# A change to a kernel

A Trainium2 kernel in raw Bass. Each change is traced through the code before it is run; then its result is given, and at the end why.

## The inputs

From the reference program:

~~~python
D_MODEL = 1024
BATCH = 1
SEQ = 256
DEPTH = 2
GRID_W = 64
CTX_LEN = 256
N_MIXERS = 2
HEAD_DIM = 64
DA_HEADS = D_MODEL // (2 * HEAD_DIM)
NA_HEADS = D_MODEL // HEAD_DIM
NA_WIN_ROWS = 8
NA_WIN_COLS = 16
D_FF = ((8 * D_MODEL + 3 * 256 - 1) // (3 * 256)) * 256
ROPE_THETA = 10000.0
Q_BLOCK = 128
EPS = 1e-6
DEPTH_2 = 1
D_CONV = D_MODEL
CONV_WIDTH = 3
MLA_HEADS = 8
QK_NOPE = 128
QK_ROPE = 64
V_HEAD = 128
Q_LORA = 256
KV_LORA = 128
MEM_LEN = 256
MEM_HEADS = 4
MEM_HEAD_DIM = D_MODEL // MEM_HEADS
N_EXPERTS = 16
EXPERT_FF = 1024
CAPACITY_FACTOR = 2
IN_COLS = 3 * D_CONV + Q_LORA + KV_LORA + QK_ROPE + 2 * D_MODEL
_drawn_inputs = setup_inputs
def setup_inputs(seed=0):
    out = dict(first_inputs(seed))
    for name, value in second_inputs(seed + 1).items():
        if name != "x":
            out[name + "_2"] = value
    return out
def setup_inputs(seed=0):
    import zlib
    import numpy as np
    out = dict(_drawn_inputs(seed))
    spreads = {}
    factors = {'norm_mix': 2.88,
     'da_lambda_q1': 4.303,
     'da_lambda_k1': 8.0,
     'da_subln': 3.575,
     'na_rpb': 8.0,
     'norm_mix_g_2': 2.962,
     'conv_b_2': 5.307,
     'q_norm_g_2': 8.0,
     'kv_norm_g_2': 8.0,
     'b_gate_2': 5.979,
     'norm_mem_g_2': 8.0,
     'norm_memkv_g_2': 8.0,
     'norm_moe_g_2': 3.894,
     'norm_final_g_2': 2.828}
    for name, (base, spread) in spreads.items():
        noise = np.random.default_rng([zlib.crc32(name.encode()), seed]).standard_normal(out[name].shape)
        drawn = base * np.exp(spread * noise) if base else spread * noise
        out[name] = __import__('jax').numpy.asarray(drawn.astype(out[name].dtype))
    for name, factor in factors.items():
        out[name] = (out[name] * factor).astype(out[name].dtype)
    return out
~~~

## The kernel

This version passes the check below. Parts that the changes do not touch are left out, as marked.

~~~python
from contextlib import ExitStack
import numpy as np
import concourse.bass as bass
from concourse import mybir
F32 = mybir.dt.float32
I32 = mybir.dt.int32
U32 = mybir.dt.uint32
ALU = mybir.AluOpType
ACT = mybir.ActivationFunctionType
AX = mybir.AxisListType
P = 128
D = 1024
KC = D // P
CTX = 256
LAT = 256
TOK = CTX + LAT
# ... lines 17 to 20 left out
HD = 64
# ... lines 22 to 29 left out
SLOTS = 8
UNIT = KC * P
EARLY = 12
WIDE = FC // 2 * P
_COLS = [("mix0", 8), ("mix1", 8), ("ffn0", 8), ("ffn1", 8), ("final", 8), ("mix2", 8), ("mem", 8), ("memkv", 8),
# ... lines 35 to 41 left out
_CONST = [("ident", 128), ("ones", 128), ("rot_a", 128), ("rot_b", 128), ("cos", LAT), ("sin", LAT), ("mask", GRID_W), ("inv", 3 * 32), ("token", 2), ("halves", 2)]
CONST, _n = {}, 0
for _name, _w in _CONST:
    CONST[_name] = (_n, _n + _w)
    _n += _w
# ... lines 47 to 55 stand in the diff
            return "used", self.u0 + (c + 1) * self.units // self.chunks
        cs, us = self.share
        if us and c % cs == cs - 1:
            return "used", self.u0 + (c // cs + 1) * us
        return "chunk", self.k0 + (c - c // cs if us else c) + 1
def plan():
# ... lines 62 to 75 stand in the diff
        *ada(1, 1),
        Stage("q1", ("wqkv1", 0), 8, 8, "A"), Stage("k1", ("wqkv1", 8), 8, 8, "A"),
        Stage("v1", ("wqkv1", 16), 8, 8, "A", share=(4, 4)),
        Stage("wo1", ("wo1", 0), 8, 8, "D"),
        *ada(1, 2),
        Stage("gu1", ("gu1", 0), 2 * FC, 2 * FC, "AD"), Stage("down1", ("down1", 0), 16, 8, "D", WIDE),
        Stage("win", ("win", 0), 27, 27, "A"), Stage("wing", ("win", 27), 16, 16, "A"),
        Stage("winr", ("win", 43), 1, 1, "A"),
        Stage("uq", ("uq", 0), 3, 12, "A", share=(4, 1)), Stage("uk", ("ukv", 0), 1, 8, "A", share=(8, 1)),
        Stage("uv", ("ukv", 1), 1, 4, "A", share=(4, 1)),
        Stage("conv", ("conv_out", 0), 8, 8, "D"), Stage("mla", ("mla_out", 0), 8, 8, "D"),
        Stage("mix", ("mix_out", 0), 8, 8, "D"),
        Stage("memq", ("memq", 0), 8, 8, "A"), Stage("memo", ("memo", 0), 8, 8, "D"),
        Stage("experts", None, 0, 0, "D"),
    ]
    Stage.readers.clear()
    unit = chunk = a = d = k = 0
    for s in stages:
        s.u0, s.c0, s.a0, s.d0, s.k0 = unit, chunk, a, d, k
        for c in range(s.chunks):
            by = s.owner[c % len(s.owner)]
            Stage.readers.append((by, (a if by == "A" else d) + c // len(s.owner) + 1))
        unit += s.units
        chunk += s.chunks
        a += {"A": s.chunks, "D": 0, "AD": s.chunks // 2}[s.owner]
        d += {"D": s.chunks, "A": 0, "AD": s.chunks // 2}[s.owner]
# ... lines 102 to 105 left out
class Steps:
    def __init__(self, eng, sem):
        self.eng, self.sem, self.n = eng, sem, 0
# ... lines 109 to 112 left out
def diffusion_moe_kernel(nc, t, out, stop=None):
    st = plan()
    ctx = ExitStack()
    with ctx:
# ... lines 117 to 120 left out
        ring = sb("ring", [P, SLOTS, WIDE])
# ... lines 122 to 125 left out
        work = sb("work", [P, 6144])
# ... lines 127 to 129 left out
        scond = sb("scond", [P, KC, 32])
# ... lines 131 to 137 left out
        ps = ctx.enter_context(nc.psum_tensor("ps", [P, 8, 512], F32))
# ... lines 139 to 141 left out
        def col(name, k=0, n=1):
            a = COL[name][0] + k
            return cols[:, a:a + n]
        ident, ones = const("ident"), const("ones")
        thirty = sb("thirty", [P, 1])
# ... lines 147 to 152 stand in the diff
        hid = big[:, 0:FC * TOK].rearrange("p (k t) -> p k t", k=FC)
        stats = work[:, 4608:5120]
        stats2 = work[:, 5120:6144].rearrange("p (b t) -> p b t", b=2)
        silu_out = work[:, 5120:6144].rearrange("p (b t) -> p b t", b=2)
        ropet = work[:, 0:2048].rearrange("p (b c t) -> p b c t", b=4, c=2)
# ... lines 158 to 162 left out
        memk = aux[:, 8192:10240].rearrange("p (c t) -> p c t", c=8)
        memv = aux[:, 10240:12288].rearrange("p (k d) -> p k d", k=2)
        x2 = xn[:, :, 0:LAT]
        h2 = hT[:, :, lat]
        memT = big[:, 0:KC * LAT].rearrange("p (k t) -> p k t", k=KC)
        sq_heads = aux[:, 0:KC * TOK].rearrange("p (k t) -> p k t", k=KC)
        E = work[:, 0:3072].rearrange("p (b c n) -> p b c n", b=3, c=2)
        PT = work[:, 3072:5120].rearrange("p (b n) -> p b n", b=4)
# ... lines 171 to 202 left out
        s_chunk = sem("chunk_computed")
        s_freeA = sem("chunk_read_by_scalar")
        s_freeD = sem("chunk_read_by_vector")
        s_grow = sem("final_weight_loaded")
        s_acopy = sem("group_sums_in_sbuf")
        s_part = sem("group_sums")
# ... lines 209 to 215 left out
        s_bc = sem("rstd_broadcast")
# ... lines 217 to 262 left out
        for n, (name, src, dst, nk, T, g, inv, m) in enumerate(norms):
# ... lines 264 to 267 left out
        MODS = [(0, 0), (0, 3), (1, 0), (1, 3)]
        def da_jobs():
            for h in range(8):
                for q in (0, 2, 1, 3):
                    n = CTX if q < 2 else TOK
                    yield dict(
# ... lines 274 to 279 left out
                        first=q == 0, evac=xn[:, h, :] if q == 3 else None, out=(0, P, TOK))
        def na_jobs():
            for h in range(HEADS):
                o, c = 64 * (h % 2), h // 2
                yield dict(
# ... lines 285 to 290 left out
                    first=h % 2 == 0, evac=xn[:, c, 0:LAT] if h % 2 else None, out=(0, P, LAT))
        def mla_jobs():
            for h in range(MLA_H):
                o = 64 * (h % 2)
                yield dict(
# ... lines 296 to 301 left out
                    first=True, evac=x2[:, h, :], out=(0, P, LAT))
        def mem_jobs():
            for h in range(MEM_H):
                yield dict(
# ... lines 306 to 311 left out
                    first=True, evac=x2[:, 2 * h:2 * h + 2, :], out=(0, P, 2 * LAT))
# ... lines 313 to 327 left out
        def _(sp):
            sp.dma_start(memT, t["memT"]).then_inc(s_mem, 16)
# ... lines 330 to 332 left out
            def stream(src, u0, off, n, width):
                full = n // SLOTS if n > 3 * SLOTS and u0 >= SLOTS else 0
                def load(i, j):
                    s = (u0 + j) % SLOTS
                    if u0 + j >= SLOTS or not isinstance(i, int):
                        sp.wait_ge(s_used, i * SLOTS + (u0 + j - SLOTS + 1))
                    sp.dma_start(ring[:, s, 0:width], src[i * SLOTS + (off + j)]).then_inc(s_land[s], 16)
                if full:
                    with sp.Fori(0, full) as i:
                        for j in range(SLOTS):
                            load(i, j)
                for j in range(full * SLOTS, n):
                    load(0, j)
            for s in st.values():
                if s.name == "memo":
# ... lines 348 to 354 stand in the diff
                    sp.dma_start(hT[:, :, lat], t["xT"]).then_inc(s_x, 16)
            u0 = st["experts"].u0
            def pair_units(i, base, pair, first):
                for part, name in enumerate(("gate", "up", "down")):
                    for j in range(16):
                        n = 16 * part + j
                        if n < first:
                            continue
                        sp.wait_ge(s_used, i * 48 + (base + n - SLOTS + 1))
                        sp.dma_start(ring[:, (base + n) % SLOTS, 0:UNIT],
                                     t[name][i * 16 + (16 * pair + KC * (j % 2) + j // 2)])\
                          .then_inc(s_land[(base + n) % SLOTS], 16)
            pair_units(0, u0 - EARLY, 0, EARLY)
            with sp.Fori(0, NE // 2 - 1) as i:
                pair_units(i, u0 - EARLY + 48, 1, 0)
# ... lines 370 to 374 left out
        def _(pool):
# ... lines 376 to 378 left out
            pool.wait_ge(s_acopy, NORM["sub"]["n"] + 1)
# ... lines 380 to 399 left out
            pool.dma_start(grow, bass.AP(t["final2"].tensor, 0, [[0, P], [1, D]])).then_inc(s_grow, 16)
        @block.tensor
        def _(pe):
            def landed(u0, i, j, per=SLOTS):
                pe.wait_ge(s_land[(u0 + j) % SLOTS], i * (16 * per // SLOTS) + 16 * ((u0 + j) // SLOTS + 1))
            def slot(u0, j):
                return (u0 + j) % SLOTS
            def banks_read(s):
                if s.a0:
                    pe.wait_ge(s_freeA, s.a0)
                if s.d0:
                    pe.wait_ge(s_freeD, s.d0)
            def bank_free(s, i, c, per=0):
                if isinstance(i, int):
                    if s.c0 + c >= 4:
                        by, n = Stage.readers[s.c0 + c - 4]
                        pe.wait_ge(s_freeA if by == "A" else s_freeD, n)
                elif s.owner == "AD":
                    base, sm = (s.a0, s_freeA) if c % 2 == 0 else (s.d0, s_freeD)
                    pe.wait_ge(sm, i * (per // 2) + (base + c // 2 - 2 + 1))
                elif s.owner == "A":
                    pe.wait_ge(s_freeA, i * per + (s.a0 + c - 3))
                else:
                    pe.wait_ge(s_freeD, i * per + (s.d0 + c - 3))
            def bank(s, c):
                return (s.c0 + c) % 4
            def computed(s, c, mm):
                if s.raises(c)[0] == "used":
                    mm.then_inc(s_used, s.share[1])
                else:
                    mm.then_inc(s_chunk, 1)
            def rows(s, rhs, T, nk=KC, per_chunk=1, ready=None):
# ... lines 432 to 438 stand in the diff
                    for k in range(kper):
                        kk = part * kper + k
                        if ready and j < per_chunk:
                            pe.wait_ge(ready[0], ready[1] + kk)
# ... lines 443 to 448 stand in the diff
                    if rest < 4:
                        banks_read(s)
# ... lines 451 to 467 stand in the diff
                s = st[f"turn{l}{g}"]
                pe.wait_ge(s_freeA, s.a0)
                bank_free(s, 0, 0)
                for c in range(4):
                    mm = pe.transpose(ps[:, bank(s, 0), c * P:(c + 1) * P], stats[:, c * P:(c + 1) * P], ident)
                computed(s, 0, mm)
            def tokens(s, lhs, ntile, after=None):
                c = 0
                for g in range(s.units // 4):
                    for j in range(4):
                        landed(s.u0, 0, 4 * g + j)
                    s0 = slot(s.u0, 4 * g)
                    for q in range(ntile):
                        bank_free(s, 0, c)
                        for k in range(KC):
                            mm = pe.matmul(ps[:, bank(s, c), 0:512], lhs(k, q),
                                           ring[:, s0:s0 + 4, k * P:(k + 1) * P], start=k == 0, stop=k == KC - 1)
                        computed(s, c, mm)
                        if after:
                            after(c)
                        c += 1
            def norm_sums(name):
                N = NORM[name]
                nk = N["nk"]
                inv = const("inv")[:, 32 * N["inv"]:32 * N["inv"] + 32]
                for k in range(nk):
                    o = 32 * (k % 4)
                    pe.wait_ge(s_sqA, N["n0"] + k + 1)
                    if name == "sub":
                        mm = pe.matmul(ps[o:o + 32, 5 + k // 4, :], inv, sq_heads[:, k, :], start=True, stop=True)
                    else:
                        mm = pe.matmul(ps[o:o + 32, 5, 0:N["T"]], inv, sq[:, k, 0:N["T"]], start=k < 4,
                                       stop=k + 4 >= nk)
                mm.then_inc(s_part, 1)
            def norm_stat(name):
                N = NORM[name]
                nt = N["T"] // P
                pe.wait_ge(s_acopy, N["n"] + 1)
                if name == "sub":
                    for b in range(2):
                        for q in range(nt):
                            mm = pe.transpose(ps[:, 4 + 3 * b, q * P:(q + 1) * P], stats2[:, b, q * P:(q + 1) * P],
                                              ident)
                else:
                    g = 32 * min(N["nk"], 4)
                    for q in range(nt):
                        mm = pe.matmul(ps[:, 4, q:q + 1], stats[0:g, q * P:(q + 1) * P], thirty[0:g, :], start=True,
                                       stop=True)
                mm.then_inc(s_stat, 1)
            def norm_whole(name):
                norm_sums(name)
                norm_stat(name)
                norm_bc(name)
            def norm_beside(name, l, g, turn_first=False):
                ada(l, g, 0, 8)
                norm_sums(name)
                ada(l, g, 8, 12)
                norm_stat(name)
                ada(l, g, 12, 16)
                if turn_first:
                    ada_turn(l, g)
                norm_bc(name)
                if not turn_first:
                    ada_turn(l, g)
# ... lines 532 to 542 stand in the diff
                def scores(j):
                    J, bf = jobs[j], j % 2
                    if j >= 2:
                        pe.wait_ge(s_exp, j - 1)
                    for p in range(2):
                        for n, (l, r, o, w) in enumerate(J["scores"][p]):
# ... lines 549 to 551 left out
                def turn(j):
                    J, bf = jobs[j], j % 3
                    pe.wait_ge(s_prob, j + 1)
                    for g, blocks in enumerate(J["groups"]):
# ... lines 556 to 558 left out
                        for n, (p, k) in enumerate(blocks):
                            src = E[:, bf, p or 0, k * P:(k + 1) * P]
                            mm = pe.transpose(ps[:, G % 2, n * P:(n + 1) * P], src, ident)
                        mm.then_inc(s_pt, 1)
                def values(j):
                    J = jobs[j]
                    if J["first"] and J["o"] >= 2:
                        pe.wait_ge(s_osb, J["o"] - 1)
                    for g, mms in enumerate(J["pv"]):
                        G = J["g0"] + g
                        pe.wait_ge(s_ptsb, G + 1)
                        for o, m, c, v, r, w, first, last in mms:
                            mm = pe.matmul(ps[o:o + m, 2 + J["o"] % 2, c:c + w], v, PT[:, G % 4, r:r + w],
                                           start=first, stop=last)
                        mm.then_inc(s_pv, 1)
                for i in range(a, b + 3):
# ... lines 575 to 578 left out
                    if a <= i - 3 < b:
                        values(i - 3)
            def all_read(s):
                if s.a1:
                    pe.wait_ge(s_freeA, s.a1)
                if s.d1:
                    pe.wait_ge(s_freeD, s.d1)
# ... lines 586 to 589 left out
                    mm = pe.matmul(ps[:, 4 + c % 4, n * LAT:(n + 1) * LAT], rot, a, start=True, stop=True)
                mm.then_inc(s_rope, 1)
            def heads_read(name):
                pe.wait_ge(s_osb, JOBS[name][3])
            pe.wait_ge(s_small, 48)
# ... lines 595 to 617 stand in the diff
            norm_beside("sub", 0, 2)
            rows(st["wo0"], lambda k: xn[:, k, :], TOK, ready=(s_nD, NORM["sub"]["n0"] + 1))
            norm_beside("n1", 1, 0)
            rows(st["gu0"], lambda k: xn[:, k, :], TOK, ready=(s_nA, NORM["n1"]["a0"] + 1))
            rows(st["down0"], lambda k: hid[:, k, :], TOK, nk=FC, per_chunk=2, ready=(s_freeD, st["gu0"].d0 + 1))
# ... lines 623 to 625 left out
            tokens(st["v1"], lambda k, q: xn[:, k, q * P:(q + 1) * P], 4)
            all_read(st["v1"])
# ... lines 628 to 633 left out
            rows(st["down1"], lambda k: hid[:, k, 0:LAT], LAT, nk=FC, per_chunk=2, ready=(s_freeD, st["gu1"].d0 + 1))
            norm_whole("nfm")
            rows(st["win"], lambda k: x2[:, k, :], LAT, ready=(s_nD, NORM["nfm"]["n0"] + 1))
            rows(st["wing"], lambda k: x2[:, k, :], LAT)
            rows(st["winr"], lambda k: x2[:, k, :], LAT)
            norm_sums("nq")
            norm_stat("nq")
            norm_bc("nq")
# ... lines 642 to 719 left out
            u0 = st["experts"].u0
            def product(i, base, part, lhs, ahead):
                for j in range(16):
                    k, e = j // 2, j % 2
                    n = 16 * part + j
                    if n < ahead:
                        src = early[:, n, :]
                    else:
                        pe.wait_ge(s_land[(base + n) % SLOTS], i * 96 + 16 * ((base + n) // SLOTS + 1))
                        src = ring[:, (base + n) % SLOTS, :]
# ... lines 730 to 763 left out
            pair_steps(0, 0, u0 - EARLY, EARLY)
            with pe.Fori(0, NE // 2 - 1) as i:
                pair_steps(i, 1, u0 - EARLY + 48, 0)
        def chunk_ready(eng, s, i, c, per=0):
            which, n = s.raises(c)
            eng.wait_ge(s_used if which == "used" else s_chunk, i * (per * s.units // s.chunks) + n)
        def square_inputs(name, k):
# ... lines 771 to 773 left out
            return {"nmem": (s_mem, 16), "n0": (s_x, 32), "sub": (s_osb, k + 1), "nq": (s_freeA, st["winr"].a1),
                    "nkv": (s_freeA, st["winr"].a1)}[name]
        @block.scalar
        def _(act):
            steps = Steps(act, c_act)
            def squares(name, only=None):
                N = NORM[name]
                dst, T = (sq_heads, TOK) if name == "sub" else (sq, N["src"].shape[-1])
                if N["n"] and not only:
                    act.wait_ge(s_part, N["n"])
                for k in range(N["nk"]) if only is None else (only,):
                    act.wait_ge(*square_inputs(name, k))
                    ins = act.activation(dst[:, k, 0:T], N["src"][:, k, :], ACT.Square)
                    if name == "nfm":
                        ins = act.activation(dst[:, k, T:2 * T], N["src"][:, k, :], ACT.Square, scale=col("final", k))
                    ins.then_inc(s_sqA, 1)
            def group_sums(name):
                N = NORM[name]
                act.wait_ge(s_part, N["n"] + 1)
                if name == "sub":
                    act.activation(stats2, ps[:, 5:7, :], ACT.Copy).then_inc(s_acopy, 1)
# ... lines 795 to 804 stand in the diff
                for k in range(KC):
                    act.wait_ge(s_nD, N["n0"] + k + 1)
                    if N["T"] == TOK:
                        act.activation(xn[:, k, 0:CTX], xn[:, k, 0:CTX], ACT.Identity,
                                       bias=mod[:, l, 8 * part + k, 0:1])
                        dst = xn[:, k, lat]
# ... lines 811 to 818 stand in the diff
                    if bias_col is not None:
                        act.activation(d, src, func, bias=bias_col(c)).then_inc(s_freeA, 1)
                    else:
                        act.activation(d, src, func, scale=scale).then_inc(s_freeA, 1)
            def silu(s, T):
                def one(i, m):
# ... lines 825 to 827 left out
                    act.activation(silu_out[:, m % 2, 0:T], ps[:, (s.c0 + 2 * m) % 4, 0:T],
                                   ACT.Silu).then_inc(s_freeA, 1)
# ... lines 830 to 834 left out
            def exps(j):
# ... lines 836 to 839 left out
                for p in range(2):
                    mm = act.activation(E[:, j % 3, p, 0:J["n"]], ps[:, 4 + 2 * bf + p, 0:J["n"]], ACT.Exp,
                                        bias=anm[:, 2 * bf + p:2 * bf + p + 1], scale=J["scale"],
                                        accum_out=asum[:, 2 * bf + p:2 * bf + p + 1])
                mm.then_inc(s_exp, 1)
            def turned(j):
                J = jobs[j]
                for g, blocks in enumerate(J["groups"]):
# ... lines 848 to 851 left out
                    act.activation(PT[:, G % 4, 0:w], ps[:, G % 2, 0:w], ACT.Copy).then_inc(s_ptsb, 1)
            def attention(name):
                a, b, _, _ = JOBS[name]
                for i in range(a, b + 2):
# ... lines 856 to 859 left out
                    if name == "da" and i - 4 >= a and jobs[i - 4]["evac"] is not None:
                        squares("sub", jobs[i - 4]["o"])
                if name == "da":
                    for h in range(jobs[b - 3]["o"], jobs[b - 1]["o"] + 1):
                        squares("sub", h)
            squares("nmem")
            act.wait_ge(s_small, 48)
# ... lines 867 to 886 stand in the diff
            squares("n1")
            group_sums("n1")
            ada_rows(1, 0)
            shift("n1")
            silu(st["gu0"], TOK)
            squares("n2")
            group_sums("n2")
            ada_rows(1, 1)
            shift("n2")
            copy_out(st["q1"], lambda c: qk[:, c, lat], scale=0.125)
            copy_out(st["k1"], lambda c: qk[:, 8 + c, :])
            copy_out(st["v1"], lambda c: vv[:, c % 4, (c // 4) * 512:(c // 4 + 1) * 512])
            attention("na")
            squares("n3")
            group_sums("n3")
            ada_rows(1, 2)
            shift("n3")
            silu(st["gu1"], LAT)
            squares("nfm")
            group_sums("nfm")
            s = st["win"]
            rest = s.units % SLOTS
            for c in range(rest):
                chunk_ready(act, s, 0, c)
                act.activation(u[:, c, :], ps[:, (s.c0 + c) % 4, 0:LAT], ACT.Copy).then_inc(s_freeA, 1)
            with act.Fori(0, s.units // SLOTS) as i:
                for c in range(rest, rest + SLOTS):
                    chunk_ready(act, s, i, c, SLOTS)
                    act.activation(big[:, bass.ds(i * (SLOTS * LAT) + c * LAT, LAT)], ps[:, (s.c0 + c) % 4, 0:LAT],
                                   ACT.Copy).then_inc(s_freeA, 1)
# ... lines 917 to 943 left out
            act.activation(xg[:, :, 0:P], ps[:, 2:4, :].rearrange("p a (k n) -> p (a k) n", k=4),
                           ACT.Copy).then_inc(s_moeA, 1)
            act.wait_ge(s_moe, 6)
            for h in range(2):
                act.activation(gT[:, 4 * h:4 * h + 4, :].rearrange("p (a g) t -> p a (g t)", a=2),
                               ps[:, 4 + 2 * h:6 + 2 * h, :], ACT.Copy).then_inc(s_moeA, 1)
            u0 = st["experts"].u0
            def pair_steps(i, pair, base):
                act.wait_ge(s_used, i * 48 + (base + 16))
                act.activation(sg, ps[:, 4, :], ACT.Silu).then_inc(s_sg, 1)
                if isinstance(i, int):
                    for k in range(KC):
                        act.wait_ge(s_moe, 7 + k)
                        act.activation(xg[:, k, P:512], ps[:, 6 + k % 2, P:512], ACT.Copy).then_inc(s_moeA, 1)
                act.wait_ge(s_hturn, i + (pair + 1))
                act.activation(hTe, ps[:, 6, :].rearrange("p (c n) -> p c n", c=4), ACT.Copy).then_inc(s_hT, 1)
                act.wait_ge(s_used, i * 48 + (base + 48))
                act.activation(ye, ps[:, 7, :], ACT.Copy).then_inc(s_ye, 1)
# ... lines 962 to 969 left out
        def _(dve):
# ... lines 971 to 974 left out
            def newton(v, y, z):
                link(dve.tensor_scalar(y.bitcast(I32), v.bitcast(I32), -0.5, float(0x5F3759DF), ALU.mult, ALU.add))
                for _ in range(3):
# ... lines 978 to 980 left out
            def rstd(name, n):
                dve.wait_ge(s_stat, NORM[name]["n"] + 1)
                v = var[:, 0:n]
                if name == "sub":
                    for b in range(2):
                        ins = dve.tensor_scalar(
                            v[:, 16 * b:16 * b + 16].rearrange("p (j q) -> p q j", j=4),
                            ps[:, 4 + 3 * b, :].rearrange("p (q j r) -> p q j r", q=4, j=4)[:, :, :, 0], EPS, None,
                            ALU.add)
                    link(ins)
                else:
# ... lines 992 to 1002 stand in the diff
                return ps[:, 6 + diags[0] % 2, 0:nt * P]
            def broadcast(r, nt):
                diagonal(r, nt)
                return spread_row(nt)
            def norm(name):
                nt = NORM[name]["T"] // P
                rstd(name, nt)
                scale(name, broadcast(rs[:, 0:nt], nt))
            def scale(name, bc):
                N = NORM[name]
                for k in range(N["nk"]):
                    src, dst = N["src"][:, k, :], N["dst"][:, k, :]
                    if N["m"] is None:
                        ins = dve.scalar_tensor_tensor(dst, src, col(N["g"], k), bc, ALU.mult, ALU.mult)
                    elif N["T"] == TOK:
                        for c, sl in enumerate((slice(0, CTX), lat)):
                            ins = dve.scalar_tensor_tensor(dst[:, sl], src[:, sl], gain[:, N["m"], k, c:c + 1],
                                                           bc[:, sl], ALU.mult, ALU.mult)
                    else:
                        ins = dve.scalar_tensor_tensor(dst, src, gain[:, N["m"], k, 1:2], bc, ALU.mult, ALU.mult)
                    ins.then_inc(s_nD, 1)
# ... lines 1024 to 1031 stand in the diff
                chunk_ready(dve, s, 0, 0)
                src = ps[:, s.c0 % 4, :].rearrange("p (c j r) -> p j c r", c=4, j=4)
                for o in range(2):
                    ins = dve.tensor_tensor(mod[:, l, 16 * g:16 * g + 16, o].rearrange("p (j c) -> p j c", j=4),
                                            src[:, :, :, o],
                                            col("ada_b", 48 * l + 16 * g, 16).rearrange("p (j c) -> p j c", j=4),
                                            ALU.add)
                ins.then_inc(s_freeD, 1)
            def gains(m, after, g):
                l, part = MODS[m]
                dve.wait_ge(s_freeD, after.d1)
                dve.scalar_tensor_tensor(gain[:, m, :, :], mod[:, l, 8 * (part + 1):8 * (part + 2), :], 1.0,
                                         col(g, 0, 8).unsqueeze(2).to_broadcast([P, 8, 2]), ALU.add,
                                         ALU.mult).then_inc(s_gain, 1)
            def gated_add(s, l, part, T):
                for c in range(KC):
                    chunk_ready(dve, s, 0, c)
                    b = (s.c0 + c) % 4
                    if T == TOK:
                        dve.scalar_tensor_tensor(hT[:, c, 0:CTX], ps[:, b, 0:CTX], mod[:, l, 8 * part + c, 0:1],
                                                 hT[:, c, 0:CTX], ALU.mult, ALU.add)
                    dve.scalar_tensor_tensor(hT[:, c, lat], ps[:, b, T - LAT:T], mod[:, l, 8 * part + c, 1:2],
# ... lines 1054 to 1059 left out
            def products(s, T):
                def one(i, m):
                    chunk_ready(dve, s, i, 2 * m + 1, 8)
                    dve.wait_ge(s_freeA, i * 4 + (s.a0 + m + 1))
                    dve.tensor_tensor(big[:, bass.ds(i * (4 * TOK) + m * TOK, T)], silu_out[:, m % 2, 0:T],
                                      ps[:, (s.c0 + 2 * m + 1) % 4, 0:T], ALU.mult).then_inc(s_freeD, 1)
# ... lines 1066 to 1079 left out
            def maxima(j):
# ... lines 1081 to 1084 left out
                dve.tensor_scalar(anm[:, 2 * bf:2 * bf + 2], m, -J["scale"], None, ALU.mult).then_inc(s_max, 1)
# ... lines 1086 to 1099 left out
            def outs(j):
                J = jobs[j]
# ... lines 1102 to 1104 left out
                src = ps[:, 2 + J["o"] % 2, 0:J["out"][2]]
                if len(J["evac"].shape) == 3:
                    src = src.rearrange("p (a t) -> p a t", a=2)
                dve.tensor_copy(J["evac"], src).then_inc(s_osb, 1)
            def attention(name):
                a, b, _, _ = JOBS[name]
# ... lines 1111 to 1117 left out
            dve.memset(thirty[:, :], 1.0 / 32)
            dve.memset(scond[:, :, :], 0.0).then_inc(s_scond, 1)
            dve.wait_ge(s_lamin, 16)
            for a in range(2):
                link(dve.tensor_tensor(small[:, 128:192], lamv[:, 2 * a, :], lamv[:, 2 * a + 1, :], ALU.mult))
                ins = dve.tensor_reduce(lams[:, a:a + 1], small[:, 128:192], AX.X, ALU.add)
                if a == 0:
# ... lines 1125 to 1141 stand in the diff
            gains(1, st["turn02"], "ffn0")
            gated_add(st["wo0"], 0, 2, TOK)
            norm("n1")
            ada(1, 0)
            gains(2, st["turn10"], "mix1")
            products(st["gu0"], TOK)
            gated_add(st["down0"], 0, 5, TOK)
            norm("n2")
            ada(1, 1)
            attention("na")
            gated_add(st["wo1"], 1, 2, LAT)
            rstd("n3", 2)
            diagonal(rs[:, 0:2], 2)
            ada(1, 2)
            gains(3, st["turn12"], "ffn1")
            dve.wait_ge(s_gain, 5)
            scale("n3", spread_row(2))
# ... lines 1159 to 1162 left out
            newton(var[:, 0:2], rs[:, 0:2], tmp[:, 0:2])
            link(dve.tensor_tensor(var[:, 2:4], rs[:, 0:2], rs[:, 0:2], ALU.mult))
# ... lines 1165 to 1170 left out
            bc = spread_row(4)
# ... lines 1172 to 1243 left out
            u0 = st["experts"].u0
# ... lines 1245 to 1270 left out
def _rope_tables(seq, first):
    f = np.float32
    if first:
        half = HD // 2
# ... lines 1275 to 1358 left out
    for n, src in (("conv_out", "w_conv_out_2"), ("mla_out", "w_mla_out_2"), ("mix_out", "w_mix_out_2"),
                   ("memq", "w_mem_q_2"), ("memkv", "w_mem_kv_2"), ("memo", "w_mem_out_2")):
        arrays[n] = _blocks(a[src][0])
    for n, src in (("gate", "w_exp_gate_2"), ("up", "w_exp_up_2"), ("down", "w_exp_down_2")):
# ... lines 1363 to 1371 left out
~~~

## The check

Each version is built for the chip and then run in the instruction-level simulator with its race detector on. The run must end, and the outputs must be finite and agree with the reference within bounds. A version can fail by a data race, a semaphore race, a deadlock, NaN or inf, wrong values, a read of memory that it has not written, or a refusal by the build. The simulator fills memory that was never written with NaN and refuses most reads of bytes that still belong to an earlier tile.

## Change 1, to the kernel above

~~~diff
--- before.py
+++ after.py
@@ -47,9 +47,10 @@
 NCONST = _n
 class Stage:
     readers = []
-    def __init__(self, name, weights, units, chunks, owner, width=UNIT, share=None):
+    def __init__(self, name, weights, units, chunks, owner, width=UNIT, share=None, beside=None):
         self.name, self.weights, self.units, self.chunks, self.owner, self.width = (
             name, weights, units, chunks, owner, width)
+        self.beside = beside
         self.share = share
     def raises(self, c):
         if self.share is None:
@@ -62,14 +63,17 @@
     def ada(l, g):
         return [Stage(f"ada{l}{g}", (f"ada{l}", 16 * g), 16, 1, "A"),
                 Stage(f"turn{l}{g}", None, 0, 1, "D", share=(1, 0))]
+    def beside(l, g):
+        return [Stage(f"ada{l}{g}", None, 0, 1, "A")]
     stages = [
-        Stage("memk", ("memkv", 0), 8, 8, "A"),
-        Stage("memva", ("memkv", 8), 4, 2, "A", share=(2, 4)),
-        *ada(0, 0),
-        Stage("memvb", ("memkv", 12), 4, 2, "A", share=(2, 4)),
-        Stage("q0", ("wqkv0", 0), 8, 8, "A"), Stage("k0", ("wqkv0", 8), 8, 8, "A"),
+        Stage("memk", ("memkv", 0), 24, 8, "A", beside=(0, 0)), *beside(0, 0),
+        Stage("turn00", None, 0, 1, "D", share=(1, 0)),
+        Stage("memv", ("memkv", 8), 8, 4, "A", share=(2, 4)),
+        Stage("q0", ("wqkv0", 0), 24, 8, "A", beside=(0, 1)), *beside(0, 1),
+        Stage("k0", ("wqkv0", 8), 8, 8, "A"),
+        Stage("turn01", None, 0, 1, "D", share=(1, 0)),
         Stage("v0", ("wqkv0", 16), 8, 8, "A", share=(4, 4)),
-        *ada(0, 1), *ada(0, 2),
+        *ada(0, 2),
         Stage("wo0", ("wo0", 0), 8, 8, "D"),
         *ada(1, 0),
         Stage("gu0", ("gu0", 0), 2 * FC, 2 * FC, "AD"), Stage("down0", ("down0", 0), 16, 8, "D", WIDE),
@@ -147,6 +151,7 @@
         lat = slice(CTX, TOK)
         sq = work[:, 0:KC * TOK].rearrange("p (k t) -> p k t", k=KC)
         diag = work[:, 4096:4608].rearrange("p (a b) -> p a b", b=P)
+        diag2 = work[:, 5120:5632].rearrange("p (a b) -> p a b", b=P)
         var, rs, tmp = small[:, 0:32], small[:, 32:64], small[:, 64:96]
         qk = big[:, 0:16 * TOK].rearrange("p (c t) -> p c t", c=16)
         vv = big[:, 8192:12288].rearrange("p (k d) -> p k d", k=4)
@@ -348,7 +353,12 @@
                     sp.wait_ge(s_used, st["mix"].u0 + 8)
                     for j in range(EARLY):
                         sp.dma_start(early[:, j, :], t["gate"][KC * (j % 2) + j // 2]).then_inc(s_early, 16)
-                if s.units:
+                if s.beside:
+                    l, g = s.beside
+                    for j in range(s.units // 3):
+                        stream(t[s.weights[0]], s.u0 + 3 * j, s.weights[1] + j, 1, s.width)
+                        stream(t[f"ada{l}"], s.u0 + 3 * j + 1, 16 * g + 2 * j, 2, UNIT)
+                elif s.units:
                     stream(t[s.weights[0]], s.u0, s.weights[1], s.units, s.width)
                 if s.name == "memk":
                     sp.dma_start(hT[:, :, 0:CTX], t["ctxT"]).then_inc(s_x, 16)
@@ -432,7 +442,7 @@
                 kper = nk // per_chunk
                 rest = s.units % SLOTS if s.units > 3 * SLOTS else s.units
                 def unit(i, j):
-                    c, part = j // per_chunk, j % per_chunk
+                    c, part = (j // 3, 0) if s.beside else (j // per_chunk, j % per_chunk)
                     landed(s.u0, i, j)
                     if part == 0:
                         bank_free(s, i, c, SLOTS // per_chunk)
@@ -443,6 +453,11 @@
                         mm = pe.matmul(ps[:, bank(s, c), 0:T], ring[:, slot(s.u0, j), k * P:(k + 1) * P], rhs(kk),
                                        start=kk == 0, stop=kk == nk - 1)
                     mm.then_inc(s_used, 1)
+                if s.beside:
+                    for j in range(s.chunks):
+                        unit(0, 3 * j)
+                        ada(*s.beside, 2 * j, 2 * j + 2, s)
+                    return
                 for j in range(rest):
                     unit(0, j)
                 if s.units > rest:
@@ -451,17 +466,19 @@
                     with pe.Fori(0, (s.units - rest) // SLOTS) as i:
                         for j in range(SLOTS):
                             unit(i, rest + j)
-            def ada(l, g, a=0, b=16):
+            def ada(l, g, a=0, b=16, host=None):
                 s = st[f"ada{l}{g}"]
-                if a == 0:
+                if a == 0 and not host:
                     bank_free(s, 0, 0)
                 for j in range(a, b):
                     k, part = j // 2, j % 2
-                    landed(s.u0, 0, j)
+                    n = 3 * k + 1 + part if host else j
+                    first = host.u0 if host else s.u0
+                    landed(first, 0, n)
                     for half in range(2):
                         o = 64 * part + 32 * half
-                        mm = pe.matmul(ps[o:o + 32, bank(s, 0), :], scond[:, k, :],
-                                       ring[:, slot(s.u0, j), half * 512:(half + 1) * 512], start=k == 0,
+                        mm = pe.matmul(ps[o:o + 32, 7 if host else bank(s, 0), :], scond[:, k, :],
+                                       ring[:, slot(first, n), half * 512:(half + 1) * 512], start=k == 0,
                                        stop=k == KC - 1)
                     mm.then_inc(s_used, 1)
             def ada_turn(l, g):
@@ -532,11 +549,11 @@
             diags = [0]
             def norm_bc(name):
                 N = NORM[name]
-                for _ in range(KC if name == "sub" else 1):
+                for h in range(KC if name == "sub" else 1):
                     diags[0] += 1
                     b = 6 + diags[0] % 2
                     pe.wait_ge(s_diag, diags[0])
-                    pe.matmul(ps[:, b, 0:N["T"]], ones, diag[:, 0:N["T"] // P, :], start=True,
+                    pe.matmul(ps[:, b, 0:N["T"]], ones, (diag, diag2)[h % 2][:, 0:N["T"] // P, :], start=True,
                               stop=True).then_inc(s_bc, 1)
             def attention(name):
                 a, b, _, _ = JOBS[name]
@@ -595,23 +612,24 @@
             pe.wait_ge(s_scond, 2)
             norm_whole("nmem")
             rows(st["memk"], lambda k: memT[:, k, :], LAT, ready=(s_nD, NORM["nmem"]["n0"] + 1))
-            norm_sums("n0")
-            tokens(st["memva"], lambda k, q: memT[:, k, q * P:(q + 1) * P], 2)
-            norm_stat("n0")
-            ada(0, 0)
-            norm_bc("n0")
-            ada_turn(0, 0)
-            tokens(st["memvb"], lambda k, q: memT[:, k, q * P:(q + 1) * P], 2)
+            def norm_tokens(c):
+                if c == 0:
+                    ada_turn(0, 0)
+                    norm_sums("n0")
+                elif c == 1:
+                    norm_stat("n0")
+                elif c == 2:
+                    norm_bc("n0")
+            tokens(st["memv"], lambda k, q: memT[:, k, q * P:(q + 1) * P], 2, norm_tokens)
             rows(st["q0"], lambda k: xn[:, k, :], TOK, ready=(s_nA, NORM["n0"]["a0"] + 1))
             rows(st["k0"], lambda k: xn[:, k, :], TOK)
+            ada_turn(0, 1)
             def rotate_two(c):
                 if c == 0:
                     pe.wait_ge(s_freeA, st["k0"].a1)
                 rotate(c, [qk[:, 2 * c, lat], qk[:, 2 * c + 1, lat]], const("rot_a"))
             tokens(st["v0"], lambda k, q: xn[:, k, q * P:(q + 1) * P], 4, rotate_two)
-            ada(0, 1)
-            ada_turn(0, 1)
-            all_read(st["turn01"])
+            all_read(st["v0"])
             pe.wait_ge(s_ropeD, 8)
             attention("da")
             heads_read("da")
@@ -795,10 +813,10 @@
                 else:
                     g = 32 * min(N["nk"], 4)
                     act.activation(stats[0:g, 0:N["T"]], ps[0:g, 5, 0:N["T"]], ACT.Copy).then_inc(s_acopy, 1)
-            def ada_rows(l, g):
+            def ada_rows(l, g, bank=None):
                 s = st[f"ada{l}{g}"]
                 chunk_ready(act, s, 0, 0)
-                act.activation(stats, ps[:, s.c0 % 4, :], ACT.Copy).then_inc(s_freeA, 1)
+                act.activation(stats, ps[:, bank or s.c0 % 4, :], ACT.Copy).then_inc(s_freeA, 1)
             def shift(name):
                 N = NORM[name]
                 l, part = MODS[N["m"]]
@@ -811,8 +829,8 @@
                     else:
                         dst = xn[:, k, 0:LAT]
                     act.activation(dst, dst, ACT.Identity, bias=mod[:, l, 8 * part + k, 1:2]).then_inc(s_nA, 1)
-            def copy_out(s, dst, T=None, scale=1.0, func=ACT.Copy, bias_col=None):
-                for c in range(s.chunks):
+            def copy_out(s, dst, scale=1.0, func=ACT.Copy, bias_col=None, only=None):
+                for c in only or range(s.chunks):
                     chunk_ready(act, s, 0, c)
                     d = dst(c)
                     src = ps[:, (s.c0 + c) % 4, 0:d.shape[-1]]
@@ -867,20 +885,23 @@
             act.wait_ge(s_scond, 1)
             act.activation(scond[:, :, 0:2], cond[:, :, :], ACT.Silu).then_inc(s_scond, 1)
             group_sums("nmem")
-            squares("n0")
-            copy_out(st["memk"], lambda c: memk[:, c, :])
-            group_sums("n0")
-            copy_out(st["memva"], lambda c: memv[:, c % 2, 0:512])
-            ada_rows(0, 0)
             act.wait_ge(s_gain, 1)
             act.activation(lams[:, 2:4], lams[:, 0:2], ACT.Exp).then_inc(s_lamex, 1)
+            copy_out(st["memk"], lambda c: memk[:, c, :])
+            ada_rows(0, 0, bank=7)
+            squares("n0")
+            def values(*only):
+                copy_out(st["memv"], lambda c: memv[:, c % 2, (c // 2) * 512:(c // 2 + 1) * 512], only=only)
+            values(0)
+            group_sums("n0")
+            values(1, 2)
             act.wait_ge(s_gain, 2)
             shift("n0")
-            copy_out(st["memvb"], lambda c: memv[:, c % 2, 512:1024])
+            values(3)
             copy_out(st["q0"], lambda c: qk[:, c, :], scale=0.125)
+            ada_rows(0, 1, bank=7)
             copy_out(st["k0"], lambda c: qk[:, 8 + c, :])
             copy_out(st["v0"], lambda c: vv[:, c % 4, (c // 4) * 512:(c // 4 + 1) * 512])
-            ada_rows(0, 1)
             attention("da")
             group_sums("sub")
             ada_rows(0, 2)
@@ -992,11 +1013,11 @@
                     link(dve.tensor_scalar(v, ps[:, 4, 0:n], EPS, None, ALU.add))
                 newton(v, rs[:, 0:n], tmp[:, 0:n])
             diags = [0]
-            def diagonal(r, nt):
-                if diags[0]:
-                    dve.wait_ge(s_bc, diags[0])
+            def diagonal(r, nt, buffer=diag, between=0):
+                if diags[0] > between:
+                    dve.wait_ge(s_bc, diags[0] - between)
                 diags[0] += 1
-                dve.tensor_tensor(diag[:, 0:nt, :], ident.unsqueeze(1).to_broadcast([P, nt, P]),
+                dve.tensor_tensor(buffer[:, 0:nt, :], ident.unsqueeze(1).to_broadcast([P, nt, P]),
                                   r.unsqueeze(2).to_broadcast([P, nt, P]), ALU.mult).then_inc(s_diag, 1)
             def spread_row(nt):
                 dve.wait_ge(s_bc, diags[0])
@@ -1024,8 +1045,12 @@
             def head_norms():
                 rstd("sub", 32)
                 link(dve.tensor_scalar(gsub, col("subln"), 1.0 - LAM_INIT, None, ALU.mult))
+                diagonal(rs[:, 0:4], 4)
                 for h in range(KC):
-                    bc = broadcast(rs[:, 4 * h:4 * h + 4], 4)
+                    bc = ps[:, 6 + diags[0] % 2, :]
+                    dve.wait_ge(s_bc, diags[0])
+                    if h + 1 < KC:
+                        diagonal(rs[:, 4 * h + 4:4 * h + 8], 4, (diag, diag2)[(h + 1) % 2], 1)
                     dve.scalar_tensor_tensor(xn[:, h, :], xn[:, h, :], gsub, bc, ALU.mult, ALU.mult).then_inc(s_nD, 1)
             def ada(l, g):
                 s = st[f"turn{l}{g}"]
@@ -1125,17 +1150,15 @@
                     link(ins)
             ins.then_inc(s_gain, 1)
             norm("nmem")
-            rstd("n0", 4)
-            bc = broadcast(rs[:, 0:4], 4)
             ada(0, 0)
             gains(0, st["turn00"], "mix0")
             dve.wait_ge(s_lamex, 1)
             link(dve.tensor_tensor(lams[:, 4:5], lams[:, 3:4], lams[:, 2:3], ALU.subtract))
             link(dve.tensor_scalar(neg_lam, lams[:, 4:5], -LAM_INIT, None, ALU.add))
             dve.wait_ge(s_gain, 2)
-            scale("n0", bc)
+            norm("n0")
+            ada(0, 1)
             rope(0, [qk[:, 2 * c:2 * c + 2, lat] for c in range(8)], const("cos"), const("sin"))
-            ada(0, 1)
             attention("da")
             head_norms()
             ada(0, 2)
~~~

### Trace

1. Hunks in order.
 - `Stage` gains a `beside` attribute.
 - `plan()` gives `memk` and `q0` 24 units each. `ada00` and `ada01` have zero units. `turn00` stands before a merged `memv`, and `turn01` stands after `k0`.
 - `diag2` is added at work columns 5120:5632.
 - The sync queue interleaves one weight unit with two modulation units.
 - `rows` runs a product unit and then two `ada` units, with `ada` accumulating in PSUM bank 7.
 - `norm_bc` alternates `diag` and `diag2`.
 - PE's opening is reordered: `ada_turn(0, 0)`, `norm_sums`, `norm_stat` and `norm_bc` for n0 become callbacks inside `tokens(st["memv"])`.
 - `ada_rows` takes a bank and `copy_out` takes `only`. The scalar order is changed to match.
 - `diagonal` gets a buffer and a lag, and `head_norms` runs one diagonal ahead.
 - DVE runs `ada(0, 0)` before n0, and `ada(0, 1)` before rope.

2. Chunk numbering. memk is 0..7, ada00 8, turn00 9, memv 10..13, q0 14..21, ada01 22, k0 23..30, turn01 31, v0 32..39. Reader counts: memk A1..8, ada00 A9, turn00 D1, memv A10..13, q0 A14..21, ada01 A22, k0 A23..30, turn01 D2, v0 A31..38. The scalar program frees memk (8), ada_rows (9), values 0 (10), values 1,2 (12), value 3 (13), q0 (21), ada_rows (22), k0 (30), v0 (38). The counts agree.

3. Does a chunk of memk become ready at the right count? With `share` None, `raises(c)` gives `self.u0 + (c + 1) * self.units // self.chunks`, which is 3(c+1). Product c is unit 3c, so s_used is 3c+1 after it and 3c+3 after its two ada units. At c=0, 4 and 7 the waits are 3, 15 and 24, each later than the product. ada00 has u0=24 and zero units, so its wait is 24, when all its matmuls are in. These are sound.

4. Ring: for memk, j=0 loads units 0,1,2, j=3 loads 9,10,11 and j=7 loads 21,22,23. Each load from unit 8 on waits for `u0 + j - SLOTS + 1`; unit 9 waits s_used 2. PE's `n = 3 * k + 1 + part` gives units 1,2 at k=0 and 22,23 at k=7. Slots and landing counts match.

5. Is bank 7 free when ada starts? nmem's broadcast takes diags=1, hence bank 7, and DVE reads it in `scale`. PE's memk unit 0 waits `ready[1] + kk` for kk 0..7, so all eight scaled outputs exist before the first ada matmul. For ada01, PE has already passed `pe.wait_ge(s_freeA, s.a0)` with 9, after the bank 7 copy, and n0's broadcast is in bank 6. Rope's bank 7 use comes after `st["k0"].a1` = 30, beyond A22.

6. Now the s_chunk order. turn00 has share (1, 0), so `raises(0)` returns ("chunk", k0+1). memv has share (2, 4): c=0 gives 0 % 2 != 1, hence ("chunk", k0+1); c=1 is "used"; c=2 is ("chunk", k0+2). The stage list puts turn00 first, directly before memv. The lines that accumulate k are left out, but k0 is assigned in list order from a running `k` that starts at 0. memk and ada00 raise only "used". Counting turn00's one chunk-type raise, turn00 waits for s_chunk 1 and memv chunk 0 for 2.

7. Which increment does PE issue first? In `tokens` the order is `computed(s, c, mm)` and then `if after: after(c)`. For c=0, memv's product ends with `mm.then_inc(s_chunk, 1)`, making 1. Only then does `norm_tokens(0)` call `ada_turn(0, 0)`, whose last transpose makes 2. The issue order is the reverse of the plan.

8. Consequence on DVE. `ada(0, 0)` runs `chunk_ready(dve, s, 0, 0)` for turn00 and passes at s_chunk 1, raised by memv chunk 0. It then reads `ps[:, s.c0 % 4, :]`, which is bank 9 % 4 = 1. PE's four transposes into bank 1 come after that increment, and also after a wait for s_freeA 9.

9. Does another wait close it? DVE's earlier work is `norm("nmem")`, finished before memk; no wait on s_freeA or on n0 precedes this read. PE's `bank_free` for turn00 waits only on readers[5], A6, the scalar copy of memk chunk 5. Nothing makes PE wait for DVE's read, nor DVE for the transposes. The Trainium skill's PSUM page says two engines on one bank and quadrant at once is a collision that hardware does not arbitrate, so bank order must come from semaphores. Here none exists.

10. Is it instead a semaphore race? Both increments come from PE matmul-type instructions, which complete in program order according to the skill's tensor engine page. The wait for 1 is always met by the same, wrong increment. It is thus a data race on bank 1. If it ran on, bank 1 would supply memk chunk 5 or partial transposes to `mod`.

11. Scalar `values(0)` waits for 2, met by turn00 after memv chunk 0, so it is merely late. At turn01 the wait is 4: PE raises memv 0, turn00, memv 2, turn01, so that one agrees, since `ada_turn(0, 1)` precedes `tokens(st["v0"])`.

12. Does turn00's position deadlock? PE there needs A9; the scalar queue reaches ada_rows after memk with s_used 24. memv chunk 3 needs D1, which DVE gives. There is no cycle.

13. Stats: `group_sums("n0")` overwrites work 4608:5120 after s_part, which PE raises after the transposes of stats. This is ordered.

14. diag2 overlaps stats2. DVE writes diag2 after `rstd("sub")` waits s_stat, raised after PE's transposes of stats2. At h=0 the next diagonal uses diag2; at h=1 it uses diag again after s_bc reaches diags-1, the matmul that read it. Broadcast bank h+1 was last read by DVE at h-1, before its s_diag increment on the in-order queue. Silu's later write to those columns follows PE's gu0 products. No fault here.

15. Weighing: bookkeeping, ring, bank 7 and diag2 hold. The swapped order of turn00 and memv chunk 0 on s_chunk leaves DVE's read of PSUM bank 1 unordered with PE's transposes on every schedule. The forecast is a data race, met early, before wrong modulation values could be compared.

Verdict before the run: it fails with a data race (chance of passing: 4 in 100).

### Result

The version failed with a data race.

~~~text
PsumBankConflict: PSUM bank conflict (core 0): DVE READ(ps) and the earlier PE WRITE(ps) both use PSUM bank 1, partitions 0-31, and nothing orders them: the earlier instruction is PE instruction #116 and engine DVE is only synchronized with PE instructions through #115.
Prior Instruction I-1466 :  PE Matmult wait:S[chunk_read_by_scalar]>=6 out=[dt.float32@ps_set+512:[[4096, 128], [1, 128]]] in=[dt.float32@cst_set:[[1188, 128], [1, 128]], dt.float32@work_set+4608:[[6144, 128], [1, 128]]] start_tensor_calc=True stop_tensor_calc=True is_transpose=True tile_size=(128, 128) tile_position=(0, 0) 
Current Instruction I-6892 : DVE TensorTensor wait:S[chunk_computed]>=1 out=[dt.float32@mod_set:[[192, 128], [2, 16]]] in=[dt.float32@ps_set+512:[[4096, 128], [32, 4], [128, 4]], dt.float32@cols_set+124:[[220, 128], [1, 16]]] op=AluOpType.add 
~~~

## Trying a fix

Steps 6 to 9 found it: I-6892's `S[chunk_computed]>=1` is met by `memv` chunk 0, PE #115, while I-1466, the first transpose of `ada_turn(0, 0)`, is PE #116. PE must issue `turn00` first, as `plan()` numbers it; `turn01` already precedes `v0`.

~~~diff
--- before.py
+++ after.py
@@ -613,7 +613,7 @@
             norm_whole("nmem")
             rows(st["memk"], lambda k: memT[:, k, :], LAT, ready=(s_nD, NORM["nmem"]["n0"] + 1))
+            ada_turn(0, 0)
             def norm_tokens(c):
                 if c == 0:
-                    ada_turn(0, 0)
                     norm_sums("n0")
                 elif c == 1:
~~~

With the transposes issued before `tokens(st["memv"])`, count 1 on `s_chunk` belongs to `turn00` and count 2 to `memv` chunk 0, as the plan says. PE's wait for A9 needs only the `memk` copies and `ada_rows(0, 0, bank=7)`, which do not need `memv`, so no cycle appears. `memv` chunk 3 still waits for D1 before it reuses bank 1. The remaining risk is a later fault in the reordered norms or in `diag2`, where the printed waits appear sufficient. Chance of passing: 85 in 100.

The patched version passed the check.

The run confirms the cure: `turn00` now takes count 1 in issue order, and the later opening and `head_norms` showed no second fault. The patched version was not run on a chip. It gives up chunk 0's products as PE work between `ada(0, 0)` and its turn.

The forecast's "needs only" is false: scalar's queue also holds `group_sums("nmem")` and `act.wait_ge(s_gain, 1)` before A9, though neither needs `memv`.

## Why change 1 failed

The deciding rule: a wait for a count protects a read only when that count cannot be reached before the instructions that write the bytes have finished. `plan()` assigns the counts in list order, and PE raises the semaphore in issue order.

Before the change the two agreed, since `ada_turn(0, 0)` stood between the `tokens` calls for `memva` and `memvb`, as `turn00` did in the list.

On a chip. DVE can put old or half-written bank 1 data into `mod`. If the accesses coincide, the Trainium skill's PSUM page gives a collision error with wrong reads.

The trace in hindsight. The forecast was right. Steps 6 to 8 decided it, with step 9's finding that no other wait orders the read, and these hold. Step 9's "finished before memk" is false: PE's first `memk` matmul waits for only the first scaled output of `nmem`, and all eight are needed only by the end of unit 0. Step 10 names too little old data: `memk` writes only columns 0 to 255 of bank 1, and DVE also reads columns from 256 on, which before the transposes hold what was there before the kernel, NaN in the simulator.

Step 6 rests on the left-out lines that accumulate `k`; the failing run's wait for 1 settles that the plan gives `turn00` count 1.

The failing run stopped at this race, with PE past memk's ring units and `ada00`'s matmuls into bank 7, so it said nothing on q0's units, `ada01`'s use of bank 7 or `diag2`. The patched version ran through them and passed, which agrees with steps 5 and 14 but tests none of them alone.

To carry over. When a change moves a stage in the plan or in an engine's program, into a callback for example, and other stages raise the same counted semaphore, list the increments in the engine's issue order and check that no waiter's count can be reached before its own producer has finished.
